# A change to a kernel

A Trainium2 kernel in raw Bass. Each change is traced through the code before it is run; then its result is given, and at the end why.

## The inputs

From the reference program:

~~~python
D_MODEL = 1024
BATCH = 1
SEQ = 256
DEPTH = 2
GRID_W = 64
CTX_LEN = 256
RMS_EPS = 1e-6
ROPE_BASE = 10000.0
FNET_GROUPS = 4
FNET_GROUP_DIM = 64
FNET_WIDTH = FNET_GROUPS * FNET_GROUP_DIM
NA_HEADS = 12
NA_HEAD_DIM = 64
NA_WIDTH = NA_HEADS * NA_HEAD_DIM
NA_KH = 8
NA_KW = 16
NA_KEYW = 2 * NA_KW
NA_NCB = GRID_W // NA_KW
AB_IN = FNET_WIDTH + 3 * NA_WIDTH
AB_OUT = FNET_WIDTH + NA_WIDTH
RET_HEADS = 4
RET_DK = D_MODEL // RET_HEADS
RET_DV = 2 * RET_DK
RET_QK = RET_HEADS * RET_DK
RET_V = RET_HEADS * RET_DV
RET_IN = 2 * RET_QK + 2 * RET_V
RET_CHUNK = 128
N_EXPERTS = 16
N_GROUPS = 4
EXPERTS_PER_GROUP = N_EXPERTS // N_GROUPS
TOP_K = 2
D_EXPERT = D_MODEL // 2
DEPTH_2 = 1
EPS = 1e-6
ATTN_GROUPS = ((128, 1), (512, 4), (2048, 16))
N_GROUPS_2 = 3
HEADS_PER_GROUP = 8
HEAD_DIM = 64
ATTN_WIDTH = HEADS_PER_GROUP * HEAD_DIM
N_ATTN_HEADS = N_GROUPS_2 * HEADS_PER_GROUP
ATTN_QKV_COLS = N_GROUPS_2 * 3 * ATTN_WIDTH
NUM_BUCKETS = 32
REL_MAX_DISTANCE = 1024
def setup_inputs(seed=0):
    out = dict(first_inputs(seed))
    for name, value in second_inputs(seed + 1).items():
        if name != "x":
            out[name + "_2"] = value
    return out
def setup_inputs(seed=0):
    import zlib
    import numpy as np
    out = dict(_drawn_inputs(seed))
    spreads = {}
    factors = {'na_rpb': 8.0,
     'norm_w_2': 3.946,
     'q_norm_w_2': 8.0,
     'k_norm_w_2': 8.0,
     'rel_bias_2': 3.478,
     'lb_fwd_2': 3.077,
     'lb_bwd_2': 3.207,
     'hg_norm_w_2': 8.0}
    for name, (base, spread) in spreads.items():
        noise = np.random.default_rng([zlib.crc32(name.encode()), seed]).standard_normal(out[name].shape)
        drawn = base * np.exp(spread * noise) if base else spread * noise
        out[name] = jnp.asarray(drawn.astype(out[name].dtype))
    for name, factor in factors.items():
        out[name] = (out[name] * factor).astype(out[name].dtype)
    return out
~~~

## The kernel

This version passes the check below. Parts that the changes do not touch are left out, as marked.

~~~python
from contextlib import ExitStack
import numpy as np
import concourse.bass as bass
from concourse import mybir
F32 = mybir.dt.float32
BF16 = mybir.dt.bfloat16
F32R = mybir.dt.float32r
I32 = mybir.dt.int32
U32 = mybir.dt.uint32
ALU = mybir.AluOpType
ACT = mybir.ActivationFunctionType
AX = mybir.AxisListType
P = 128
D = 1024
KT = D // P
SEQ = 256
T = 2 * SEQ
CTX, LAT = slice(0, SEQ), slice(SEQ, T)
# ... lines 19 to 28 left out
HD = 64
# ... lines 30 to 63 left out
def columns(*parts):
    at, out = 0, {}
    for name, n in parts:
        out[name] = slice(at, at + n)
        at += n
    return out, at
CST, CST_N = columns(("ident", P), ("ones", P), ("ones64", P), ("flip", P), ("flip64", P), ("tri", P), ("iota", P), ("tie", 16), ("tok", 8), ("row1", 16), ("fold", 16))
# ... lines 71 to 83 left out
def constants():
# ... lines 85 to 87 left out
    cst[:, CST["ident"]] = np.eye(P)
    cst[:, CST["ones"]] = 1
    same64 = i128[:, None] // HD == i128[None] // HD
    cst[:, CST["ones64"]] = same64
    cst[:, CST["flip"]] = np.eye(P)[::-1]
    cst[:, CST["flip64"]] = same64 * (i128[:, None] % HD + i128[None] % HD == HD - 1)
# ... lines 94 to 101 left out
    same = (i128[:, None] // 64 == i128[None] // 64)
    ca[:, CA["dft64"]] = np.concatenate([np.tile(np.cos(w64), (2, 2)) * same, np.tile(np.sin(w64), (2, 2)) * same], 1)
    w256 = 2 * np.pi * (np.outer(np.arange(256), np.arange(256)) % 256) / 256
    tiles = lambda m: m.reshape(2, P, SEQ).transpose(1, 0, 2).reshape(P, 2 * SEQ)
# ... lines 106 to 139 left out
def build(nc, w_all, h0, smalls, rpb, cst_d, ca_d, cb_d, cc_d, sel_d, toep_d, xtok_d, y_d, out_d):
    ctx = ExitStack()
    with ctx:
# ... lines 143 to 146 left out
        ps = ctx.enter_context(nc.psum_tensor("ps", [P, 8, 512], F32))
# ... lines 148 to 163 left out
        inv_rms = sb("inv_rms", T)
        tiny = sb("tiny", 64)
        eps_col, eps2_col = tiny[:, 32:33], tiny[:, 34:35]
# ... lines 167 to 184 left out
        def area(at, cols):
            assert at + cols <= 30400
            return arena[:, at:at + cols]
        def area_r(at, cols):
            assert at + cols <= 30400
            return arena_r[:, at:at + cols]
        ident = cst[:, CST["ident"]]
# ... lines 192 to 196 left out
        mod_rows = [area(at, 512).rearrange("p (k t) -> p k t", k=2) for at in (28352, 28864)]
# ... lines 198 to 213 left out
        mix_w = [area_r(at, 1024) for at in (13312, 14336, 15360, 25728, 26752)]
# ... lines 215 to 221 left out
        xtok = area(0, 4096).rearrange("p (t c) -> p t c", t=4)
        slots = area(4096, 4096).bitcast(BF16).rearrange("p (t e s) -> p t e s", t=4, e=EXPERTS)
        xg = area(8192, 2048).rearrange("p (b c) -> p b c", b=2)
        es = area(10240, 1024).rearrange("p (b f) -> p b f", b=2)
        eh = area(11264, 1024).rearrange("p (b f) -> p b f", b=2)
        ey = area(12288, 2048).rearrange("p (b c) -> p b c", b=2)
        ehT_hi, ehT_lo = (area_r(at, 512).rearrange("p (k s) -> p k s", k=4) for at in (0, 512))
        cg = area(0, 8192).rearrange("p (w t c) -> p w t c", w=2, t=4)
        rt = area(14336, 1024)
        rt_cols = area(8192, 512)
        rt2 = area(15360, 512)
        qR = area(0, 2048).rearrange("p (h ab t) -> p h ab t", h=4, ab=2)
        kR = area(2048, 4096).rearrange("p (h ab t) -> p h ab t", h=4, ab=2)
        vR = area(6144, 8192).rearrange("p (t c) -> p t c", t=4)
        gR = area(14336, 4096).rearrange("p (m t) -> p m t", m=16)
        cb = area(18432, CB_N)
        decayT = area(21504, 2048).rearrange("p (b k t) -> p b k t", b=2, k=4)
        scoreT = area(23552, 2048).rearrange("p (b k t) -> p b k t", b=2, k=4)
        oR = area(25600, 1024).rearrange("p (m t) -> p m t", m=4)
        sqR = area(26624, 1024).rearrange("p (m t) -> p m t", m=4)
        rope_t = area(27648, 2048).rearrange("p (b h t) -> p b h t", b=2, h=4)
        irR = area(29696, SEQ)
        reto_x = reto_xs[:, :].rearrange("p (m t) -> p m t", m=16)
        reto_lo = reto_los[:, :].rearrange("p (m t) -> p m t", m=16)
        reto_w = [area_r(at, 1024) for at in range(4096, 14336, 1024)]
        dec_t = area(29952, 128)
        ret_x = [area_r(at, 2048).rearrange("p (k t) -> p k t", k=KT) for at in (23552, 25600)]
        ret_xx = area_r(23552, 4096).rearrange("p (s k t) -> p s k t", s=2, k=KT)
        ret_w = [area_r(at, 1024) for at in (14336, 15360, 16384, 17408, 22528, 23552, 24576)]
        z1 = area(0, 12288).rearrange("p (s h t) -> p s h t", s=6, h=8)
        z1m = area(0, 12288).rearrange("p (m t) -> p m t", m=48)
        zf = z1[:, 0:2]
        q_b, g_b, zgA, zgB = z1[:, 2], z1[:, 3], z1[:, 4], z1[:, 5]
        ib = area(12288, 2048).rearrange("p (t c) -> p t c", t=2)
        lf = area(14336, 4096).rearrange("p (d h t) -> p d h t", d=2, h=8)
        bc = area(18432, 4096).rearrange("p (d h t) -> p d h t", d=2, h=8)
        cc = area(22528, CC_N)
        pt_b = area(24576, 1024).rearrange("p (b j i) -> p b j i", b=2, j=2)
        sq_b = area(25600, 512).rearrange("p (b t) -> p b t", b=2)
        fac = area(26624, 320).rearrange("p (d n h c) -> p d n h c", d=2, n=5, h=8)
        fac_b = area(26944, 160).rearrange("p (n h c) -> p n h c", n=5, h=8)
        ones_at = area(30304, 16)
        r8 = inv_rms[0:HG, 0:SEQ]
        L1K, L2K, L2Q, L3K, L3Q = range(5)
        heads = lambda at: area(at, 1024).rearrange("p (h x) -> p h x", h=HG)
        level = [[hT[:, :, 0:P], heads(27648), heads(28672), hT[:, :, P:SEQ], heads(0)],
                 [heads(1024), heads(3072), heads(4096), heads(2048), heads(5120)]]
        decs = area(27104, 128).rearrange("p (d h c) -> p d h c", d=2, h=8)
        lbt = area(27232, 128)
        toep = area(29696, 512)
        mrg = inv_rms[:, SEQ:2 * SEQ]
        z_x = XT_lo[:, :, CTX]
        z2 = area(14336, 7168).rearrange("p (m t) -> p m t", m=28)
        v2 = area(21504, 3072).rearrange("p (g t c) -> p g t c", g=3, t=2)
        bias2 = [area(at, 1536).rearrange("p (e x) -> p e x", e=2) for at in (0, 1536, 3072, 24576)]
        probs2 = [area(at, 1536).rearrange("p (e x) -> p e x", e=2) for at in (12288, 27648, 26112)]
# ... lines 278 to 284 stand in the diff
        fullest = ctx.enter_context(nc.sbuf_tensor("fullest", [P, 1], I32))
        tok_bf = ctx.enter_context(nc.sbuf_tensor("tok_bf", [P, 8], BF16))
        ld_h2 = sem("ld_h2")
        ld_cst, ld_sm, ld_h, ld_rpb, ld_ca, ld_cb, ld_cc = map(sem, (
            "ld_cst", "ld_sm", "ld_h", "ld_rpb", "ld_ca", "ld_cb", "ld_cc"))
        ld_sel = [sem(f"ld_sel{i}") for i in range(2)]
        ld_bias2 = [sem(f"ld_bias2{j}") for j in range(4)]
        w_full = [sem(f"w_full{j}") for j in range(SLOTS)]
        w_free = [sem(f"w_free{j}") for j in range(SLOTS)]
        c2_ready, mod_ready, tick_ready = sem("c2_ready"), sem("mod_ready"), sem("tick_ready")
        nm_sq, nm_ms, nm_std, nm_tmp, nm_x = map(sem, ("nm_sq", "nm_ms", "nm_std", "nm_tmp", "nm_x"))
        nm_lo, dw_hi, dw_lo, dw_used = map(sem, ("nm_lo", "dw_hi", "dw_lo", "dw_used"))
        res_done = sem("res_done")
        dve_step = sem("dve_step")
        mx_mm, mx_ev = sem("mx_mm"), sem("mx_ev")
        fn_mm, fn_ev = sem("fn_mm"), sem("fn_ev")
        bias_ready = sem("bias_ready")
        sx_s, sx_neg, sx_e, sx_p, sx_t, sx_c, sx_o, sx_ev = map(sem, (
            "sx_s", "sx_neg", "sx_e", "sx_p", "sx_t", "sx_c", "sx_o", "sx_ev"))
        MIX_UNITS = 22
        rt_mm, rt_sig, gate_ready, gT_mm, gT_ev, gb_mm, gb_ev = map(sem, (
            "rt_mm", "rt_sig", "gate_ready", "gT_mm", "gT_ev", "gb_mm", "gb_ev"))
        up1, up3, silu_rdy, gated_rdy, hid_rdy, dn_mm, dn_free = map(sem, (
            "up1", "up3", "silu_rdy", "gated_rdy", "hid_rdy", "dn_mm", "dn_free"))
        xt_mm, xt_ev, x_st, sel_rdy, pos_mm, full_rdy, slots_rdy, ix_mm, ix_rdy = map(sem, (
            "xt_mm", "xt_ev", "x_st", "sel_rdy", "pos_mm", "full_rdy", "slots_rdy", "ix_mm", "ix_rdy"))
        f_x, f_xa, f_xd, f_u1, f_u3, f_s, f_h, f_ht, f_he, f_d, f_ya, f_hh, f_cmb, f_cT = map(sem, (
            "f_x", "f_xa", "f_xd", "f_u1", "f_u3", "f_s", "f_h", "f_ht", "f_he", "f_d", "f_ya", "f_hh", "f_cmb", "f_cT"))
        f_c = sem("f_c")
        hi_rdy, lo_rdy, split_used, mr_mm, mr_ev, mt_mm, mt_ev = map(sem, (
            "hi_rdy", "lo_rdy", "split_used", "mr_mm", "mr_ev", "mt_mm", "mt_ev"))
        xg_ld, y_st = ([[sem(f"{n}{i}{j}") for j in range(2)] for i in range(2)] for n in ("xg_ld", "y_st"))
        c_ld = [sem(f"c_ld{i}") for i in range(3)]
        rp_mm, rp_ev, rope_done, lg_ready, dk_arg, dk_exp, nm_part, rs_mm, rs_rdy, ro_mm, ro_ev, rn_mm, rn_std, rn_rdy = \
            map(sem, ("rp_mm", "rp_ev", "rope_done", "lg_ready", "dk_arg", "dk_exp", "nm_part", "rs_mm", "rs_rdy",
                      "ro_mm", "ro_ev", "rn_mm", "rn_std", "rn_rdy"))
        xo_hi = sem("xo_hi")
        z1_mm, z1_ev, ib_mm, ib_ev = map(sem, ("z1_mm", "z1_ev", "ib_mm", "ib_ev"))
        f_rdy, lf_rdy, b_rdy, e_rdy = map(sem, ("f_rdy", "lf_rdy", "b_rdy", "e_rdy"))
        lv_rdy, gs_mm, pt_rdy, ho_mm, ho_ev, go_rdy, hn_mm, hn_std, hb_mm, hg_done = map(sem, (
            "lv_rdy", "gs_mm", "pt_rdy", "ho_mm", "ho_ev", "go_rdy", "hn_mm", "hn_std", "hb_mm", "hg_done"))
        lb_e, lb_s, tz_mm, tz_rdy, tz_st = map(sem, ("lb_e", "lb_s", "tz_mm", "tz_rdy", "tz_st"))
        z2_mm, z2_ev = map(sem, ("z2_mm", "z2_ev"))
        qn_mm, qn_std, qn_rcp, qn_bc, qn_done = map(sem, ("qn_mm", "qn_std", "qn_rcp", "qn_bc", "qn_done"))
        ya_mm, ya_ev, yb_mm, yb_ev, yo_mm, yo_ev, out_done = map(sem, (
            "ya_mm", "ya_ev", "yb_mm", "yb_ev", "yo_mm", "yo_ev", "out_done"))
        def slot(n, pattern=None, **kw):
            s = ring[:, (n % SLOTS) * BLK:(n % SLOTS + 1) * BLK]
            return s.rearrange(pattern, **kw) if pattern else s
        DW_MIX, DW_MO, DW_RET, DW_RETO, DW_Z, DW_LAST = 4, 24, 32, 80, 96, 96 + 96
        LO_MO, LO_RET, LO_RETO, LO_Z, LO_G, LO_AT, LO_ZG = 8, 16, 32, 36, 44, 52, 56
        NORM_AT = [0, KT, 2 * KT, 4 * KT, 5 * KT, 6 * KT, 7 * KT]
        NORM_COLS = [(0, T), (0, T), (0, T), (SEQ, T), (SEQ, T)]
        ROUTER_K = [(0, 2, 4, 6, 1, 3, 5, 7), range(KT)]
        def squares_of(i):
            if i == 1:
                return area(0, 4096).rearrange("p (k t) -> p k t", k=KT)
            return XT[:, :, CTX] if i == 4 else XT[:, :, slice(*NORM_COLS[i])]
# ... lines 343 to 348 left out
        def na_q(seg, q):
            return slice(seg * SEQ + q * P, seg * SEQ + (q + 1) * P)
        def half(h):
            return slice(HD * (h % 2), HD * (h % 2) + HD)
# ... lines 353 to 369 left out
        def mix_half(j):
            return j % 4, slice(4 * (j // 4), 4 * (j // 4) + 4)
# ... lines 372 to 376 left out
        mo_w = [area_r(at, 1024).rearrange("p (k m) -> p k m", k=KT) for at in (13312, 14336, 15360, 11264, 12288)]
# ... lines 378 to 394 left out
        def last_hi(p):
            if p < 8 and p % 6 < 2:
                return XT_lo[:, :, SEQ + p % 6 * P:SEQ + p % 6 * P + P]
            at = 1024 * (p % 4 - 2) if p in (2, 3) else 1024 * (p - 2) if p < 6 else 1024 * (p % 4)
            if 12 <= p < 16:
                at = (12288, 26112, 27648, 4608)[p - 12]
            return area_r(at, 1024).rearrange("p (k m) -> p k m", k=4 if 8 <= p < 12 else KT)
# ... lines 402 to 434 left out
        def z_piece(p):
            if p < 8:
                return B_IB + p // 4, p % 4, True, area_r((18432 if p < 4 else 14336) + 1024 * (p % 4), 1024)
            if p < 56:
                at = 8192 + 1024 * (p % 4)
                if p >= 40 and p % 4 < 2 or p >= 48:
                    at = 24576 + 1024 * (p % 2)
                return B_Z1 + (p - 8) // 4, p % 4, False, area_r(at, 1024)
# ... lines 443 to 544 left out
        def _(pe):
# ... lines 546 to 569 left out
            def mod_cols_of(a, bank, after=1):
# ... lines 571 to 573 left out
                at = 8 * (after - 1)
                for c in range(4):
                    last = nc.tensor.matmul(ps[:, bank, at + 2 * c:at + 2 * c + 2], rows_of(a)[:, c // 2, c % 2 * P:(c % 2 + 1) * P],
# ... lines 577 to 590 left out
            def norm_after(layer, k):
                if layer == 0:
                    norm_sum(2, k)
                else:
                    norm_sum(4, k, weight=sum_w[:, k:k + 1].broadcast_to([P, P]))
# ... lines 596 to 610 left out
            def router(layer):
# ... lines 612 to 621 left out
                def turn_tokens(tt):
                    if tt >= 2:
                        pe.wait_ge(xt_ev, 4 * layer + tt - 1)
                    for k in range(KT):
                        last = nc.tensor.transpose(ps[:, 1 + 2 * (tt % 2) + k // 4, (k % 4) * P:(k % 4 + 1) * P],
                                                   XT[:, k, t0 + tt * P:t0 + (tt + 1) * P], ident)
# ... lines 628 to 654 left out
            def spread_gates(layer):
# ... lines 656 to 658 left out
                for tt in tts:
                    last = nc.tensor.matmul(ps[0:16, 1, tt * P:(tt + 1) * P], rt[:, tt * 16:tt * 16 + 16], ident,
# ... lines 661 to 671 left out
            def routed(layer):
# ... lines 673 to 696 left out
                def turn_rows(e, j, half_e, first):
# ... lines 698 to 701 left out
                    for k in range(KT):
                        last = nc.tensor.transpose(ps[:, k // 4, (k % 4) * P:(k % 4 + 1) * P],
                                                   xg[:, j, k * P:(k + 1) * P], ident)
                    last.then_inc(f_x, 1)
                def turn_hidden(j, c2):
                    for k in (2 * c2, 2 * c2 + 1):
                        last = nc.tensor.transpose(ps[:, 4, k * P:(k + 1) * P], eh[:, j, k * P:(k + 1) * P], ident)
                    last.then_inc(f_ht, 1)
                def turn(e, j, first, last_e, half_e):
# ... lines 711 to 735 left out
                    for k in range(4):
# ... lines 737 to 739 left out
                        for n in range(2):
                            cols = slice(n * 512, (n + 1) * 512)
# ... lines 742 to 764 left out
                for m in range(KT):
                    if m >= 2:
                        pe.wait_ge(f_cT, (KT - 1) * layer + m - 1)
                    for t in range(nt):
                        if m == 0:
                            pe.wait_ge(f_cmb, 4 * layer + t + 1)
                        last = nc.tensor.transpose(ps[:, m % 2, t * P:(t + 1) * P], cg[:, 0, t, m * P:(m + 1) * P], ident)
# ... lines 772 to 852 left out
            for b in range(1, 5):
# ... lines 854 to 861 left out
                if b >= 3:
                    each, first = (4, 14) if b == 3 else (2, 16)
                    for tt in range(4):
                        pe.wait_ge(mx_ev, unit - 3)
                        toks = slice(tt * P, (tt + 1) * P)
# ... lines 867 to 894 left out
            for i in range(len(NA_PAIRS) + 3):
# ... lines 896 to 908 left out
                if 0 <= i - 2 < len(NA_PAIRS):
# ... lines 910 to 914 left out
                    for e in range(2):
                        for kt in range(n):
                            last = nc.tensor.transpose(
                                ps[:, 4 + (e * n + kt) // 4, (e * n + kt) % 4 * P:((e * n + kt) % 4 + 1) * P],
                                probs0[:, u % 2, e, kt * P:(kt + 1) * P], ident)
                    last.then_inc(sx_t, 1)
                if i >= 3:
# ... lines 922 to 927 left out
                    for kt in range(n):
                        for e in range(2):
                            h = 2 * hp + e
                            last = nc.tensor.matmul(ps[half(e), 6 + u % 2, 0:P], Vt[:, kt, h * HD:(h + 1) * HD],
# ... lines 932 to 957 left out
            for b in range(12):
                n = B_RET + b
                for m in range(4):
# ... lines 961 to 963 left out
                    if b in RET_V:
                        toks = slice(m % 2 * P, m % 2 * P + P)
# ... lines 966 to 1045 left out
            def z_rows(p, k, tt, out):
                toks = slice(tt * P, tt * P + P)
# ... lines 1048 to 1069 left out
                    release(B_Z1 + u // 2)
            pe.wait_ge(ld_cc, 16)
            nc.tensor.matmul(ps[0:24, 6, 0:511], sm[0:BUCKETS, SM["rel_bias"]], cc[0:BUCKETS, CC["minus_hot"]],
                             start=True, stop=True).then_inc(tz_mm, 1)
            pe.wait_ge(z1_ev, 24)
            def gla_scores(h):
                if h >= 2:
                    pe.wait_ge(pt_rdy, h - 1)
                A, B = h % 2, 2 + h % 2
                def part(c, n, at, width, keys, queries, bank=A):
                    p0 = CH * (c % 4)
                    return nc.tensor.matmul(ps[p0:p0 + CH * n, bank, at:at + width], keys, queries, start=True, stop=True)
                for d in range(2):
                    for c in range(NCH):
                        t = slice(c * CH, (c + 1) * CH)
                        if d == 0:
                            part(c, 1, c // 4 * SEQ + c * CH, CH, bc[:, d, h, t], lf[:, d, h, t])
                        else:
                            part(c, 1, c // 4 * CH, CH, bc[:, d, h, t], lf[:, d, h, t], B)
                for i in range(4):
                    for d in range(2):
                        k, q = 2 * i + d, 2 * i + 1 - d
                        part(k, 1, k // 4 * SEQ + q * CH, CH, level[d][L1K][:, h, i * CH:(i + 1) * CH],
                             lf[:, d, h, q * CH:(q + 1) * CH])
                for j in range(2):
                    for d in range(2):
                        pair = slice(64 * j, 64 * j + 64)
                        part(2 * d, 2, j * SEQ + j * P + 64 * (1 - d), 64, level[d][L2K][:, h, pair], level[d][L2Q][:, h, pair])
                for d in range(2):
                    last = part(0, 4, d * SEQ + (1 - d) * P, P, level[d][L3K][:, h], level[d][L3Q][:, h])
                last.then_inc(gs_mm, 1)
            def gla_square(h):
                pe.wait_ge(ho_ev, h + 1)
                nc.tensor.matmul(ps[0:HG, 6, 0:SEQ], ones_at[:, 7 - h:15 - h], sq_b[:, h % 2],
                                 start=(h == 0), stop=(h == HG - 1)).then_inc(hn_mm, 1)
            def gla_spread(i):
                pe.wait_ge(hn_std, 2)
                if i:
                    pe.wait_ge(hg_done, i)
                for e in range(2):
                    last = nc.tensor.matmul(ps[:, 6, e * SEQ:(e + 1) * SEQ], ident[0:HG, 2 * i + e:2 * i + e + 1].broadcast_to([HG, P]),
                                            r8, start=True, stop=True)
                last.then_inc(hb_mm, 1)
            pe.wait_ge(tz_rdy, 1)
            pe.wait_ge(lv_rdy, 1)
            gla_scores(0)
            for h in range(HG):
                if h + 1 < HG:
                    gla_scores(h + 1)
                pe.wait_ge(pt_rdy, h + 1)
                if h >= 2:
                    pe.wait_ge(go_rdy, h - 1)
                chain(ps[:, 4 + h % 2, 0:SEQ],
                      [(ib[:, j, h * P:(h + 1) * P], pt_b[:, h % 2, j]) for j in range(2)]).then_inc(ho_mm, 1)
                if h:
# ... lines 1125 to 1148 stand in the diff
                    u = 2 * b + hf
                    if u >= 6:
                        pe.wait_ge(z2_ev, u - 5)
                    if b < 7:
                        for m in range(2):
                            if 1 <= 2 * u + m <= 4:
                                gla_spread(2 * u + m - 1)
                            elif 2 * u + m == 5:
                                pe.wait_ge(hg_done, 4)
# ... lines 1158 to 1168 stand in the diff
                            p = 4 * b + k // 2
                            if hf == 0 and k % 2 == 0:
                                pe.wait_ge(dw_lo, DW_Z + 56 + p + 1)
                            last = z_rows(56 + p, k, hf, ps[:, u % 6, :])
                            if hf == 1 and k % 2 == 1 and k < KT - 1:
                                last.then_inc(dw_used, 1)
                        last.then_inc(z2_mm, 1)
                release(B_Z2 + b)
            pe.wait_ge(qn_done, 12)
            pe.wait_ge(z2_ev, 20)
            def last_tile(p, out, x_hi, x_lo, first_x=None, tile=slice(0, P)):
                w, w2 = last_hi(p), last_part(p, ring_r)
                pe.wait_ge(dw_lo, DW_LAST + p + 1)
                n = 4 if 8 <= p < 12 else KT
                for k in range(n):
                    if first_x is not None:
                        pe.wait_ge(nm_lo, first_x + k + 1)
                    last = three_terms(out, w[:, k, tile], w2[:, k, tile], x_hi[:, k], x_lo[:, k], k == 0, k == n - 1)
                return last
            def gated_tile(m):
                if m >= 4:
                    pe.wait_ge(yb_ev, m - 3)
                if m == 0:
                    pe.wait_ge(sx_neg, AT0 + len(AT_PAIRS))
                last_tile(m, ps[:, m % 4, 0:SEQ], g_hi, g_lo, LO_G if m == 0 else None).then_inc(yb_mm, 1)
                if m % 4 == 3:
                    release(B_PB + m // 4)
            for i in range(len(AT_PAIRS) + 3):
                if i < len(AT_PAIRS):
                    hp, q = AT_PAIRS[i]
                    if i:
                        pe.wait_ge(sx_neg, AT0 + i)
                    for g in range(AT_G):
                        for e in range(2):
                            last = nc.tensor.matmul(ps[:, 2 * e + g // 2, (g % 2) * SEQ:(g % 2 + 1) * SEQ],
                                                    z2[half(e), 4 + 8 * g + hp, q * P:(q + 1) * P],
                                                    z2[half(e), 8 + 8 * g + hp, :], start=True, stop=True)
                    last.then_inc(sx_s, 1)
                if i >= 3:
                    u = i - 3
                    hp, q = AT_PAIRS[u]
                    pe.wait_ge(sx_c, AT0 + u + 1)
                    if u:
                        pe.wait_ge(sx_ev, AT0 + u)
                    for kt in range(6):
                        for e in range(2):
                            h = 2 * hp + e
                            last = nc.tensor.matmul(ps[half(e), 7, 0:P],
                                                    v2[:, kt // 2, kt % 2, h * HD:(h + 1) * HD],
                                                    probsT2[:, (6 * e + kt) * P:(6 * e + kt + 1) * P],
                                                    start=(kt == 0), stop=(kt == 5))
                    last.then_inc(sx_o, 1)
                if 0 <= i - 2 < len(AT_PAIRS):
                    u = i - 2
                    pe.wait_ge(sx_p, AT0 + u + 1)
                    for t in range(12):
                        last = nc.tensor.transpose(ps[:, 4 + t // 4, t % 4 * P:(t % 4 + 1) * P],
                                                   probs2[u % 3][:, t // 6, t % 6 * P:(t % 6 + 1) * P], ident)
# ... lines 1227 to 1233 left out
            for m in range(8):
                if m >= 3:
                    pe.wait_ge(ya_ev, m - 2)
                last_tile(8 + m // 2, ps[:, 4 + m % 3, 0:SEQ], at_hi, at_lo, LO_AT if m == 0 else None,
                          slice(m % 2 * P, m % 2 * P + P)).then_inc(ya_mm, 1)
# ... lines 1239 to 1243 left out
        def _(act):
# ... lines 1245 to 1251 left out
            def table(func):
                nc.scalar.activation(tiny[:, 36:37], eps_col, func)
# ... lines 1254 to 1256 left out
            def norm_root(i):
                a, b = NORM_COLS[i]
                act.wait_ge(nm_ms, i + 1)
                nc.scalar.activation(inv_rms[:, 0:b - a], ps[:, 7, 0:b - a], ACT.Sqrt, bias=eps2_col if i == 4 else eps_col,
                                     scale=1.0 / D).then_inc(nm_std, 1)
            def norm_roots(layer):
                norm_root(2 * layer + 2)
                if layer == 1:
                    act.wait_ge(nm_ms, 6)
                    nc.scalar.activation(inv_rms[:, LAT], ps[:, 6, 0:SEQ], ACT.Sqrt, bias=eps_col, scale=1.0 / D).then_inc(nm_std, 1)
            def norm_hi(i, k, seg, n, to, both=False):
# ... lines 1268 to 1270 left out
                for dst in (to[:, k], part)[:2 if both else 1]:
                    last = nc.scalar.activation(dst, part, ACT.Identity, scale=gains[:, i, k, seg:seg + 1],
                                                bias=modc[:, i // 2, 24 * (i % 2) + k, seg:seg + 1])
                last.then_inc(nm_x, 1)
            def norm_out(i):
                a, b = NORM_COLS[i]
                act.wait_ge(mod_ready, i + 2)
                for n, k in enumerate(ROUTER_K[i // 2]):
                    act.wait_ge(nm_tmp, NORM_AT[i] + n + 1)
                    for seg in range(1) if i == 1 and k % 2 else range(a // SEQ, 2):
                        part = XT[:, k, seg * SEQ:(seg + 1) * SEQ]
                        last = nc.scalar.activation(part, part, ACT.Identity, scale=gains[:, i, k, seg:seg + 1],
                                                    bias=modc[:, i // 2, 24 * (i % 2) + k, seg:seg + 1])
# ... lines 1284 to 1307 left out
            def routed(layer):
# ... lines 1309 to 1365 left out
                table(ACT.Sqrt)
# ... lines 1367 to 1420 left out
            table(ACT.Sqrt)
# ... lines 1422 to 1430 left out
            for k in range(KT):
                act.wait_ge(mod_ready, 1 + k // 4)
                act.wait_ge(nm_tmp, k + 1)
                for seg in range(2):
                    toks = slice(seg * SEQ, (seg + 1) * SEQ)
                    last = nc.scalar.activation(mix_x[:, k, toks], XT[:, k, toks], ACT.Identity, scale=gains[:, 0, k, seg:seg + 1],
                                                bias=modc[:, 0, k, seg:seg + 1])
# ... lines 1438 to 1447 left out
            for u in range(22):
# ... lines 1449 to 1457 left out
                nc.scalar.activation(dst, ps[:, u % 4, 0:(256 if 14 <= u < 18 else 512)], ACT.Copy,
                                     scale=0.125 if 2 <= u < 8 else 1.0).then_inc(mx_ev, 1)
# ... lines 1460 to 1485 left out
            for i in range(len(NA_PAIRS) + 2):
# ... lines 1487 to 1494 left out
                if i < len(NA_PAIRS):
# ... lines 1496 to 1499 left out
                    for e in range(2):
                        last = nc.scalar.activation(probs0[:, i % 2, e, 0:nk], ps[:, 2 * (i % 2) + e, 0:nk], ACT.Exp,
                                                    bias=stat[:, 8 * i + e:8 * i + e + 1],
# ... lines 1503 to 1513 left out
            table(ACT.Sqrt)
# ... lines 1515 to 1540 left out
            def decays(h):
# ... lines 1542 to 1545 left out
                nc.scalar.activation(decayT[:, h % 2, 0:2].rearrange("p k t -> p (k t)"), cb[:, CB["ctx_f"]], ACT.Exp,
                                     scale=dec_t[:, 48 + h:49 + h])
                nc.scalar.activation(rope_t[:, h % 2, 0:2].rearrange("p k t -> p (k t)"), cb[:, CB["ctx_b"]], ACT.Exp,
                                     scale=dec_t[:, 52 + h:53 + h]).then_inc(dk_exp, 1)
# ... lines 1550 to 1577 left out
            for h in range(RET_H):
# ... lines 1579 to 1591 left out
                nc.scalar.activation(irR, ps[:, 4, 0:SEQ], ACT.Sqrt, bias=eps_col, scale=1.0 / 512).then_inc(rn_std, 1)
# ... lines 1593 to 1602 left out
            reto_rows(3)
            for p in range(6, 10):
                reto_split(p)
            table(ACT.Sqrt)
            for m in range(KT):
                act.wait_ge(*((rp_ev, 48 + m + 1) if m < KT - 1 else (res_done, 3)))
                norm_square(3, m)
                if m < 6:
                    reto_split(10 + m)
            norm_root(3)
            norm_out(3)
            router(1)
            by_load(act, 1, routed, dense)
            for k in range(KT):
                act.wait_ge(nm_tmp, NORM_AT[4] + k + 1)
                nc.scalar.activation(z_x[:, k], XT[:, k, LAT], ACT.Copy).then_inc(nm_x, 1)
            for p in range(4, 12):
                z_split(p)
            act.wait_ge(lb_s, 1)
            nc.scalar.activation(lbt[:, 48:80], lbt[:, 16:48], ACT.Exp).then_inc(lb_e, 1)
            funcs = (ACT.Sigmoid, ACT.Sigmoid, ACT.Copy, ACT.Silu, ACT.Sigmoid, ACT.Sigmoid)
            for u in range(4):
                act.wait_ge(ib_mm, u + 1)
                nc.scalar.activation(ib[:, u % 2, (u // 2) * 512:(u // 2 + 1) * 512], ps[:, u, :], ACT.Copy).then_inc(ib_ev, 1)
            for u in range(24):
                act.wait_ge(z1_mm, u + 1)
                nc.scalar.activation(z1m[:, 2 * u:2 * u + 2], ps[:, (u + 4) % 6, :].rearrange("p (m t) -> p m t", m=2),
                                     funcs[u // 4]).then_inc(z1_ev, 1)
                for p in (12 + 2 * u, 13 + 2 * u):
                    if p < 56:
                        z_split(p)
                if u in (8, 9):
                    act.wait_ge(f_rdy, u - 7)
                    nc.scalar.activation(lf[:, u - 8], zf[:, u - 8], ACT.Ln).then_inc(lf_rdy, 1)
                if u in (12, 13):
                    act.wait_ge(b_rdy, u - 11)
                    nc.scalar.activation(lf[:, u - 12], bc[:, u - 12], ACT.Exp)
                    nc.scalar.activation(bc[:, u - 12], bc[:, u - 12], ACT.Exp, scale=-1.0).then_inc(e_rdy, 1)
            z_split(56)
            for h in range(HG):
                act.wait_ge(ho_mm, h + 1)
                if h >= 2:
                    act.wait_ge(hn_mm, h - 1)
                nc.scalar.activation(sq_b[:, h % 2], ps[:, 4 + h % 2, 0:SEQ], ACT.Square).then_inc(ho_ev, 1)
                if h >= HG - 2:
                    z_split(57 + h - (HG - 2))
            act.wait_ge(hn_mm, HG)
            nc.scalar.activation(r8, ps[0:HG, 6, 0:SEQ], ACT.Sqrt, bias=eps_col[0:HG], scale=1.0 / P).then_inc(hn_std, 1)
            for p in range(59, 61):
                z_split(p)
            for u in range(20):
                act.wait_ge(z2_mm, u + 1)
                src = ps[:, u % 6, :]
                if u < 2:
                    nc.scalar.activation(z2[:, 2 * u:2 * u + 2], src.rearrange("p (m t) -> p m t", m=2), ACT.Silu).then_inc(z2_ev, 1)
# ... lines 1658 to 1664 stand in the diff
                for p in (range(61 + 2 * u, 63 + 2 * u) if u < 14 else range(0)):
                    z_split(p)
                if 4 <= u < 12:
                    act.wait_ge(hg_done, HG // 2)
                    nc.scalar.activation(g_hi[:, u - 4], g_b[:, u - 4], ACT.Copy).then_inc(xo_hi, 1)
                if u in (14, 16):
                    for p in range(89 + 4 * ((u - 14) // 2), 93 + 4 * ((u - 14) // 2)):
# ... lines 1672 to 1679 stand in the diff
                    act.wait_ge(w_full[n % SLOTS], 16 * (n // SLOTS + 1))
                act.wait_ge(*last_free(p))
                nc.scalar.activation(last_hi(p), last_part(p, ring), ACT.Copy).then_inc(dw_hi, 1)
            def attended_hi(hp):
                act.wait_ge(sx_ev, AT0 + 2 * hp + 2)
                nc.scalar.activation(at_hi[:, hp], z2[:, hp], ACT.Copy).then_inc(xo_hi, 1)
            last_split(0)
            last_split(1)
            for i in range(len(AT_PAIRS) + 2):
                if i >= 3:
                    act.wait_ge(sx_t, AT0 + i - 2)
                    if i >= 4:
                        act.wait_ge(sx_o, AT0 + i - 3)
                    nc.scalar.activation(probsT2, ps[:, 4:7, :].rearrange("p b k -> p (b k)"), ACT.Copy).then_inc(sx_c, 1)
                if i < len(AT_PAIRS):
                    act.wait_ge(sx_neg, AT0 + i + 1)
                    for e in range(2):
                        p2 = probs2[i % 3][:, e]
                        last = nc.scalar.activation(p2, p2, ACT.Exp, scale=-1.0, bias=stat2[:, 8 * i + e:8 * i + e + 1],
                                                    accum_out=stat2[:, 8 * i + 2 + e:8 * i + 3 + e])
                    last.then_inc(sx_e, 1)
                if i in (5, 7, 9):
                    attended_hi((i - 5) // 2)
                if i >= len(AT_PAIRS):
                    last_split(i - len(AT_PAIRS) + 2)
            act.wait_ge(sx_t, AT0 + len(AT_PAIRS))
            act.wait_ge(sx_o, AT0 + len(AT_PAIRS) - 1)
            nc.scalar.activation(probsT2, ps[:, 4:7, :].rearrange("p b k -> p (b k)"), ACT.Copy).then_inc(sx_c, 1)
            last_split(4)
            last_split(5)
            attended_hi(3)
            for p in range(6, 16):
                last_split(p)
            for m in range(8):
                act.wait_ge(yb_ev, KT + m + 1)
                nc.scalar.activation(zg_hi[:, m], zgA[:, m], ACT.Copy).then_inc(xo_hi, 1)
                if m % 2:
                    last_split(16 + m // 2)
        @block.vector
        def _(dve):
            steps = [0]
            def link(ins):
                steps[0] += 1
                ins.then_inc(dve_step, 1)
                dve.wait_ge(dve_step, steps[0])
            def mods_out(a, bank, at=0):
                dve.wait_ge(mt_mm, 12 if a == 10 else a + 1)
                layer, m = a // 12, 4 * (MOD_ORDER[a] if a < 4 else a % 12)
                nc.vector.tensor_tensor(modc[:, layer, m:m + 4], ps[:, bank, at:at + 8].rearrange("p (m s) -> p m s", s=2),
                                        sm[:, SM["ada_b"]][:, 48 * layer + m:48 * layer + m + 4].unsqueeze(2).broadcast_to([P, 4, 2]),
                                        ALU.add).then_inc(mt_ev, 1)
                if a in (1, 3):
                    dve.wait_ge(mt_ev, a + 1)
                    half_k = slice(m - 8, m - 4)
                    nc.vector.scalar_tensor_tensor(
                        gains[:, 0, half_k], modc[:, 0, m:m + 4], 1.0,
                        sm[:, SM["norm_g"]][:, half_k].unsqueeze(2).broadcast_to([P, 4, 2]), ALU.add, ALU.mult
                    ).then_inc(mod_ready, 1)
                elif a % 6 == 3:
                    dve.wait_ge(mt_ev, a + 1)
                    n = a // 6
                    nc.vector.scalar_tensor_tensor(
                        gains[:, n], modc[:, layer, m - 4:m + 4], 1.0,
                        sm[:, SM["norm_g"]][:, KT * n:KT * (n + 1)].unsqueeze(2).broadcast_to([P, KT, 2]), ALU.add, ALU.mult
                    ).then_inc(mod_ready, 1)
            def norm(i):
                a, b = NORM_COLS[i]
                r = inv_rms[:, 0:b - a]
                dve.wait_ge(nm_std, i + 1)
                if i in (2, 4):
                    r = inv_rms[:, (LAT, CTX)[i // 4]]
# ... lines 1751 to 1781 left out
            def rank(src, out, q):
                bj = src.unsqueeze(2).broadcast_to([P, q, 4, 4])
                bi = src.unsqueeze(3).broadcast_to([P, q, 4, 4])
                gt = rt[:, 192:192 + 16 * q].rearrange("p (q i j) -> p q i j", q=q, i=4)
                eq = rt[:, 448:448 + 16 * q].rearrange("p (q i j) -> p q i j", q=q, i=4)
                tie = cst[:, CST["tie"]].unsqueeze(1).broadcast_to([P, q, 16])
# ... lines 1788 to 1793 left out
            def router(layer):
# ... lines 1795 to 1803 left out
                link(nc.vector.tensor_tensor(biased.rearrange("p (t e) -> p t e", t=nt), scores.rearrange("p (t e) -> p t e", t=nt),
                                             sm[:, SM["router_b"]].unsqueeze(1).broadcast_to([P, nt, 16]), ALU.add))
# ... lines 1806 to 1811 left out
                nc.vector.tensor_tensor(v3(rk), v3(rk), grk.unsqueeze(2).broadcast_to([P, q, 4]), ALU.mult).then_inc(sel_rdy, 1)
# ... lines 1813 to 1816 left out
                nc.vector.tensor_tensor(rt[:, 0:16 * nt].rearrange("p (t e) -> p t e", t=nt), val.rearrange("p (t e) -> p t e", t=nt),
                                        den.unsqueeze(2).broadcast_to([P, nt, 16]), ALU.mult).then_inc(gate_ready, 1)
# ... lines 1819 to 1824 left out
            def routed(layer):
# ... lines 1826 to 1833 left out
                at, val, top = rt2[:, 0:n16], rt2[:, 64:64 + n16], rt2[:, 128:128 + n16]
                tmp, tmp2 = rt2[:, 192:192 + n16], rt2[:, 256:256 + n16]
                rmax, rsum, gmax, gmin = (rt2[:, 320 + 8 * j:320 + 8 * j + nt] for j in range(4))
                link(nc.vector.scalar_tensor_tensor(at, ps[:, 5, 0:n16], 1.0, chosen, ALU.add, ALU.mult))
                link(nc.vector.tensor_scalar(at, at, -1.0, None, ALU.add))
                def hot(t, a, b):
                    shape = [P, b - a, P]
                    return nc.vector.tensor_tensor(slots[:, t, a:b], cst[:, CST["iota"]].unsqueeze(1).broadcast_to(shape),
                                                   at[:, 16 * t + a:16 * t + b].unsqueeze(2).broadcast_to(shape), ALU.is_equal)
# ... lines 1843 to 1856 left out
                link(nc.vector.tensor_tensor(te(tmp), te(ps[:, 5, 0:n16]), cst[:, CST["row1"]].unsqueeze(1).broadcast_to([P, nt, 16]), ALU.add))
# ... lines 1858 to 1861 left out
                link(nc.vector.tensor_tensor(te(top), te(val), rmax.unsqueeze(2).broadcast_to([P, nt, 16]), ALU.is_equal))
# ... lines 1863 to 1880 left out
                def gate_half(e, j, c2):
                    cols = slice(c2 * 256, c2 * 256 + 256)
# ... lines 1883 to 1977 left out
            link(nc.vector.memset(pick, 0.0))
            for e in range(2):
                nc.vector.memset(pick[half(e), 46 + e:47 + e], 1.0)
            nc.vector.memset(c2s[:, :], 0.0)
            nc.vector.memset(eps2_col, EPS * EPS)
            nc.vector.memset(eps_col, EPS).then_inc(tick_ready, 1)
# ... lines 1984 to 1989 left out
            link(nc.vector.reciprocal(inv_rms[:, 0:T], inv_rms[:, 0:T]))
            dve.wait_ge(ld_h, 16)
            dve.wait_ge(ld_h2, 16)
            def scaled(k):
                nc.vector.tensor_tensor(XT[:, k], hT[:, k], inv_rms[:, 0:T], ALU.mult).then_inc(nm_tmp, 1)
# ... lines 1995 to 2036 left out
            for q in range(2):
                b = bias_na[:, q].rearrange("p h (r c) -> p (h r) c", c=GRID_W)
                shape = [P, NA_H * ROWS, GRID_W]
                link(nc.vector.tensor_tensor(b, b, ca[:, CA["keep"]].unsqueeze(1).broadcast_to(shape), ALU.mult))
                bias_rdy = nc.vector.tensor_tensor(b, b, ca[:, CA["shut"]].unsqueeze(1).broadcast_to(shape), ALU.add)
# ... lines 2042 to 2105 left out
            for k in range(KT + 1):
                if k < KT:
                    nc.vector.tensor_tensor(XT[:, k, LAT], hT[:, k, LAT], inv_rms[:, LAT], ALU.mult).then_inc(nm_tmp, 1)
# ... lines 2109 to 2113 left out
            link(nc.vector.reciprocal(inv_rms[:, CTX], inv_rms[:, CTX]))
            for k in range(KT):
                nc.vector.tensor_tensor(XT[:, k, CTX], hT[:, k, CTX], inv_rms[:, CTX], ALU.mult).then_inc(nm_tmp, 1)
# ... lines 2117 to 2130 left out
            cos = cb[:, CB["rcos"]].unsqueeze(1).broadcast_to([P, 4, SEQ])
            sin = cb[:, CB["rsin"]].unsqueeze(1).broadcast_to([P, 4, SEQ])
# ... lines 2133 to 2179 left out
            for h in range(RET_H):
# ... lines 2181 to 2194 left out
                link(nc.vector.tensor_tensor(g, g, irR.unsqueeze(1).broadcast_to([P, 4, SEQ]), ALU.mult))
# ... lines 2196 to 2214 left out
            for k in range(KT + 1):
                if k < KT:
                    nc.vector.scalar_tensor_tensor(XT[:, k, LAT], hT[:, k, LAT], final_w[:, k:k + 1], inv_rms[:, CTX],
# ... lines 2218 to 2224 left out
            link(nc.vector.reciprocal(inv_rms[:, LAT], inv_rms[:, LAT]))
            for k in range(KT):
                last = nc.vector.scalar_tensor_tensor(hT[:, k, LAT], hT[:, k, LAT], final_g[:, k:k + 1], inv_rms[:, LAT],
                                                      ALU.mult, ALU.mult)
            link(last)
            def gla_decay(d):
                dve.wait_ge(z1_ev, 4 * (d + 1))
                for h in range(HG):
                    at = 8 * d + h
                    last = nc.vector.tensor_scalar(zf[:, d, h], zf[:, d, h], tiny[:, at:at + 1], lbt[:, 112 + at:113 + at],
# ... lines 2235 to 2244 left out
                    last = nc.vector.tensor_tensor_scan(bc[:, d, h, ::step], cc[:, CC["runs"]], lf[:, d, h, ::step], 0.0,
                                                        ALU.mult, ALU.add)
# ... lines 2247 to 2271 left out
            def gla_levels(d):
                K, Q = (x.rearrange("p h (c t) -> p h c t", t=CH) for x in (bc[:, d], lf[:, d]))
                by4 = lambda n: (fac[:, 0] if d == 0 else fac_b)[:, n].unsqueeze(3).broadcast_to([P, HG, 4, CH])
# ... lines 2275 to 2278 left out
                for n, x, first in ((L2K, bc, 2 * d), (L2Q, lf, 2 - 2 * d)):
# ... lines 2280 to 2282 left out
                    last = nc.vector.tensor_tensor(to, of, by.unsqueeze(3).broadcast_to([P, 2 * HG, 2, CH]), ALU.mult)
# ... lines 2284 to 2286 left out
            v16 = lambda at: lbt[:, at:at + 16].rearrange("p (d h) -> p d h", d=2)
# ... lines 2288 to 2317 left out
            for h in range(HG):
# ... lines 2319 to 2325 left out
                link(nc.vector.tensor_tensor(
                    mrg.rearrange("p (k c t) -> p k c t", k=2, c=4),
                    ps[:, 2 + h % 2, 0:2 * CH].rearrange("p (k t) -> p k t", k=2).unsqueeze(2).broadcast_to([P, 2, 4, CH]),
                    cc[:, CC["mask_b"]].rearrange("p (c t) -> p c t", c=4).unsqueeze(1).broadcast_to([P, 2, 4, CH]), ALU.mult))
# ... lines 2330 to 2351 left out
            dve.wait_ge(qn_std, 1)
            nc.vector.reciprocal(rr2, rr2).then_inc(qn_rcp, 1)
# ... lines 2354 to 2428 left out
def weight_blocks(w, rows, cols):
    k, m = w.shape
    b = w.reshape(k // rows, rows // P, P, m // cols, cols)
    return b.transpose(0, 3, 2, 1, 4).reshape(-1, P, rows // P * cols)
def kernel(**inputs):
# ... lines 2434 to 2463 left out
    rows = lambda v: np.broadcast_to(v.reshape(1, -1), (P, v.size))
# ... lines 2465 to 2468 left out
    smalls = np.concatenate([
        c2, columns_of(a["ada_b"].reshape(-1)), columns_of(a["norm_g"].reshape(-1)), columns_of(a["final_norm_g"]),
        columns_of(a["norm_w_2"].reshape(-1)),
        a["router_w"].reshape(KT, P, 16).transpose(1, 0, 2).reshape(P, KT * 16), rows(a["router_b"]),
        rows(a["ret_decay"]), np.tile(a["q_norm_w_2"][0].T, (2, 1)), np.tile(a["k_norm_w_2"][0].T, (2, 1)), lb,
# ... lines 2474 to 2487 left out
~~~

## The check

Each version is built for the chip and then run in the instruction-level simulator with its race detector on. The run must end, and the outputs must be finite and agree with the reference within bounds. A version can fail by a data race, a semaphore race, a deadlock, NaN or inf, wrong values, a read of memory that it has not written, or a refusal by the build. The simulator fills memory that was never written with NaN and refuses most reads of bytes that still belong to an earlier tile. The race detector takes semaphore waits and drains, with what follows from them, as order. Queue order serves between TensorE's matmuls and transposes, except in the row-tile case below; on another engine it does not order a compute instruction's write after an earlier compute instruction's read, whatever the distance. It also counts as data races, when nothing orders them, two engines on one PSUM bank and 32-partition quadrant, reads included; two matmuls from different row tiles of one tiling mode into one bank and quadrant; and two Pool instructions in which different Q7 cores both read or both write the same 16 partitions, the cores being counted from each operand's start partition. A wait on an engine's compute instruction covers its earlier compute instructions. Most reads of SBUF or PSUM bytes last written under another tensor's name are refused, padding included.

## Change 1, to the kernel above

~~~diff
--- before.py
+++ after.py
@@ -278,7 +278,7 @@
         sq2 = area(4608, 1024).rearrange("p (b t) -> p b t", b=2)
         pick = area(30208, 96)
         probsT2 = area(4608, 1536)
-        rr2 = inv_rms[0:48, 0:SEQ]
+        rr2 = inv_rms[:, 0:SEQ]
         stat2 = inv_rms[:, SEQ:2 * SEQ]
         slot_tok = ctx.enter_context(nc.sbuf_tensor("slot_tok", [P, EXPERTS], I32))
         tok_row = ctx.enter_context(nc.sbuf_tensor("tok_row", [P, 8], I32))
@@ -1125,24 +1125,25 @@
                     gla_square(h - 1)
             gla_square(HG - 1)
             pe.wait_ge(go_rdy, HG)
-            def sum_heads(v):
-                pe.wait_ge(z2_ev, v + 3)
+            def sum_heads(r):
+                pe.wait_ge(z2_ev, 2 * r + 4)
                 for m in range(2):
-                    i = 2 * v + m
-                    last = nc.tensor.matmul(ps[0:48, 6, 0:SEQ], pick[:, 46 - 2 * i:94 - 2 * i], sq2[:, v % 2, m * SEQ:(m + 1) * SEQ],
-                                            start=(i == 0), stop=(i == 23))
+                    for b2 in range(2):
+                        j, at = 2 * (r % 2) + b2, 4 * (r // 2) + 2 * m
+                        last = nc.tensor.matmul(ps[32 * j:32 * j + 32, 6, 0:SEQ], pick[:, 46 - at:78 - at],
+                                                sq2[:, b2, m * SEQ:(m + 1) * SEQ], start=(at == 0), stop=(at == 10))
                 last.then_inc(qn_mm, 1)
             def spread_heads(v):
                 if v == 0:
                     pe.wait_ge(qn_rcp, 1)
                 else:
                     pe.wait_ge(qn_done, v)
+                rows = slice(32 * (v % 4), 32 * (v % 4) + 32)
                 for m in range(2):
-                    i = 2 * v + m
                     for e in range(2):
+                        i = rows.start + 4 * (v // 4) + 2 * m + e
                         last = nc.tensor.matmul(ps[half(e), 6, m * SEQ:(m + 1) * SEQ],
-                                                ident[0:48, 2 * i + e:2 * i + e + 1].broadcast_to([48, HD]), rr2,
-                                                start=True, stop=True)
+                                                ident[rows, i:i + 1].broadcast_to([32, HD]), rr2[rows], start=True, stop=True)
                 last.then_inc(qn_bc, 1)
             for b in range(10):
                 for hf in range(2):
@@ -1158,11 +1159,11 @@
                             pe.wait_ge(dw_lo, DW_Z + 56 + 2 * u + m + 1)
                             last = z_tile(56 + 2 * u + m, ps[:, u % 6, m * SEQ:(m + 1) * SEQ])
                         last.then_inc(z2_mm, 1)
-                        if u >= 3:
-                            sum_heads(u - 3)
+                        if u >= 4 and u % 2 == 0:
+                            sum_heads((u - 4) // 2)
                     else:
                         if u == 14:
-                            sum_heads(11)
+                            sum_heads(5)
                         for k in range(KT):
                             if u >= 15 and k % 3 == 1 and 3 * (u - 15) + k // 3 < 12:
                                 spread_heads(3 * (u - 15) + k // 3)
@@ -1658,7 +1659,7 @@
                 elif u < 14:
                     nc.scalar.activation(z2[:, 2 * u:2 * u + 2], src.rearrange("p (m t) -> p m t", m=2), ACT.Copy)
                     if u >= 4:
-                        act.wait_ge(qn_mm, u - 3)
+                        act.wait_ge(qn_mm, (u - 4) // 2 + 1)
                     nc.scalar.activation(sq2[:, u % 2], src, ACT.Square).then_inc(z2_ev, 1)
                 else:
                     nc.scalar.activation(v2[:, (u - 14) // 2, u % 2], src, ACT.Copy).then_inc(z2_ev, 1)
@@ -1672,8 +1673,8 @@
                         if p < 96:
                             z_split(p)
                 if u == 13:
-                    act.wait_ge(qn_mm, 12)
-                    nc.scalar.activation(rr2, ps[0:48, 6, 0:SEQ], ACT.Sqrt, bias=eps_col[0:48], scale=1.0 / HD).then_inc(qn_std, 1)
+                    act.wait_ge(qn_mm, 6)
+                    nc.scalar.activation(rr2, ps[:, 6, 0:SEQ], ACT.Sqrt, bias=eps_col, scale=1.0 / HD).then_inc(qn_std, 1)
             def last_split(p):
                 n = B_PB + p // 4 if p < 8 else B_PA if p < 12 else B_WO + (p - 12) // 4
                 if p % 4 == 0:
~~~

### Trace

1. The hunks, in order.
 - `rr2` grows from `inv_rms[0:48, 0:SEQ]` to all 128 partitions.
 - `sum_heads(v)`, 12 calls of two matmuls into `ps[0:48, 6]`, becomes `sum_heads(r)`, 6 calls of four matmuls into `ps[32j:32j+32, 6, 0:256]`. It touches `pick`, `sq2`, `z2_ev` and `qn_mm`.
 - `spread_heads(v)` contracts over 32 rows, `ident[rows, ...]` and `rr2[rows]`, instead of 48. It writes bank 6.
 - The calls move to even u from 4 to 12 (r = 0..4), and to u = 14 (r = 5).
 - On ACT, the wait before writing `sq2` becomes `(u - 4) // 2 + 1`, and the final wait becomes 6. The Sqrt covers 128 partitions.

2. Which tile lands in which row? Call r reads both buffers of `sq2`. Buffer b2 holds the squares of u = 2r+2+b2, because ACT writes `sq2[:, u % 2]` and 2r+2 is even. With v = u-2 = 2r+b2, j = 2(r%2)+b2 equals v%4, and r//2 equals v//4.
 - r=0: v=0 goes to quadrant 0 and v=1 to quadrant 1, rows 0..3 of each.
 - r=3: v=6 and 7, quadrants 2 and 3, at = 4 and 6.
 - r=5: v=10 and 11, quadrants 2 and 3, at = 8 and 10.
 
 `pick` has ones at column 46 for the lower half and 47 for the upper. In `pick[:, 46 - at:78 - at]` those are output rows at and at+1. The slice runs from 36:68 (at=10) to 46:78 (at=0), inside 96 columns. Head e of tile m is therefore in row 32(v%4)+4(v//4)+2m+e. The spread reads `i = rows.start + 4 * (v // 4) + 2 * m + e`, the same row. The mapping agrees.

3. Do the four accumulations disturb each other? Each quadrant has `start` only at at=0: r=0 for quadrants 0 and 1, r=1 for quadrants 2 and 3, with m=0. Each has `stop` at at=10, in r=4 and r=5. Every quadrant gets at = 0, 2, 4, 6, 8, 10 once. The Trainium skill's PSUM page says that on trn2 a first matmul clears bits over the bank in the written quadrants only, so r=1 opening quadrants 2 and 3 leaves the open sums of 0 and 1 alone. All 32 rows of a quadrant are output by its first matmul, rows 12..31 as zeros from the zero columns of `pick`, so no row is left unwritten or stale.

4. Are the 32-column outputs and 32-row operands legal? The sums have K=128 and start at output partition 0, 32, 64 or 96. `part` already has `p0 = CH * (c % 4)`, the same output form. In the spread both operands start at `rows.start`, again 0, 32, 64 or 96, with 32 rows. The Trainium skill's TensorE page lists these four starts for row tiles. The output is 64 partitions at 0 or 64. Row start 96 on inputs is the least exercised form among the printed lines; the page allows it, so it closes there.

5. Row tiles: can two spreads from different row tiles meet in bank 6? Spread 0 uses rows 0..31 and spread 1 rows 32..63, both writing all quadrants of bank 6, so queue order does not serve. For v > 0 there is `pe.wait_ge(qn_done, v)`, placed before the matmuls. The DVE lines that raise `qn_done` are left out, but they consume the spread announced by `qn_bc`, whose increment is on the last matmul of spread v-1, and that protocol is unchanged. Inside one spread all four matmuls have the same row tile. In the sums all matmuls use the full 128 rows, so only column tiles differ. Spread 0 follows `qn_rcp`, which follows the ACT read, which follows all sums. No pair is unordered.

6. Is `sq2` read only after it is written? `pe.wait_ge(z2_ev, 2 * r + 4)`: `z2_ev` rises once per u, so for r=0 value 4 means u=0..3 are done, squares of u=2 and 3 included. For r=3 value 10 means u=8 and 9. For r=5 value 14 means u=12 and 13. Is it overwritten early? ACT at u=4 and 5 waits for `qn_mm` 1, the last matmul of r=0. At u=6 and 7 it waits for 2, and at u=12 and 13 for 5. Each covers the call that read the previous pair. Both directions hold.

7. Does the slower release close a cycle?
 - PE u=4 issues its tiles, raises `z2_mm` to 5, then r=0 waits for `z2_ev` 4. ACT u=2 and u=3 take no `qn_mm` wait, so this arrives.
 - PE u=6 needs the low part of piece 69. ACT splits 69 at its u=4, after `qn_mm` 1, already issued at PE u=4.
 - PE u=8 needs piece 73, split at ACT u=6 after `qn_mm` 2, from PE u=6. That call waits for `z2_ev` 6, ACT u=5, which needs `qn_mm` 1.
 - PE u=13 needs piece 83, split at ACT u=11 after `qn_mm` 4, from PE u=10.
 - PE u=14 calls r=5 before its rows and waits for `z2_ev` 14. ACT u=13 needs `qn_mm` 5, from PE u=12, whose wait is for `z2_ev` 12, ACT u=11.
 - ACT after u=13 waits for 6, which r=5 gives.
 
 The bodies of `z_split` and its DVE partner are left out. Their pieces and releases are unaltered, and no printed wait on `qn_mm` keeps an old value.

8. Bank 6 before the sums: `gla_spread` filled it up to tile 4, and tile 5 (u=2) has `pe.wait_ge(hg_done, 4)`. The first sum is at u=4, later on PE, so the DVE reads are finished. The projection outputs use `u % 6`, banks 0..5. After the sums, ACT's 128-partition read follows `qn_mm` 6, whose carrier is the last matmul, with nothing in bank 6 until `qn_rcp`. The attention transposes, reaching bank 6, come after `qn_done` 12. No bank conflict follows.

9. The wider `rr2`: partitions 48..127 of `inv_rms[:, 0:SEQ]` are newly overwritten. Earlier readers there are the DVE normalisations, whose printed uses stand before the head loop. ACT waits for `qn_mm` 6, PE raised it after `hg_done` 4, and a wait on an engine's compute instruction covers its earlier compute instructions. `r8` sits in the first 8 partitions; its PE readers precede the sums. `stat2` and `mrg` occupy columns 256..511 and do not overlap. The name of the tensor is the same.

10. Could an unused row produce NaN? Rows 12..31 of a quadrant hold 0, so Sqrt gives sqrt(1e-6) = 1e-3, with `eps_col` set on all partitions, and `reciprocal(rr2, rr2)` gives 1000. `ident` multiplies that by 0 in the spread. Everything is finite, and the reciprocal reads only rows that ACT wrote, after `qn_std` 1. The scale stays 1/HD.

11. Weighing: mapping, groups, buffer reuse, wait values and the widened buffer all close. The riskiest new access is the spread from four different row tiles into one bank, closed by `pe.wait_ge(qn_done, v)`. The remaining doubt is left-out lines that might count `qn_mm`, and the builder's view of operands starting at partition 96. The forecast is that the version passes.

Verdict before the run: it passes the check (chance of passing: 85 in 100).

### Result

The version passed the check. It also gave the right result on a Trainium2 chip.

## Why change 1 passed

A near version failed with a data race:

~~~text
PsumBankConflict: PSUM bank conflict (core 0): PE WRITE(ps) and the earlier PE WRITE(ps) both use PSUM bank 6, partitions 0-31, and nothing orders them: the earlier instruction is PE instruction #9129 and engine PE is only synchronized with PE instructions through #9101. PSUM collision: two Tensor Engine matmuls from different row tiles (stationary operands at SBUF partitions 0 and 32, tiling mode 32x64) write the same PSUM bank quadrant (partitions 0-63 and 0-63) without ordering. The PE array runs different row tiles of one tiling mode concurrently; on trn2 this is NRT error 1004 (PSUM_COLLISION) at 4 or more fp32 columns per matmul and silently wrong sums at 1-2 columns.
[cut]
~~~

From that version to this one:

~~~diff
--- before.py
+++ after.py
@@ -1128,7 +1128,9 @@
             def sum_heads(r):
                 pe.wait_ge(z2_ev, 2 * r + 4)
-                for j in range(4):
-                    last = nc.tensor.matmul(ps[32 * j:32 * j + 32, 6, 0:SEQ], pick[:, 46 - 2 * r:78 - 2 * r],
-                                            sq2[:, j // 2, j % 2 * SEQ:(j % 2 + 1) * SEQ], start=(r == 0), stop=(r == 5))
+                for m in range(2):
+                    for b2 in range(2):
+                        j, at = 2 * (r % 2) + b2, 4 * (r // 2) + 2 * m
+                        last = nc.tensor.matmul(ps[32 * j:32 * j + 32, 6, 0:SEQ], pick[:, 46 - at:78 - at],
+                                                sq2[:, b2, m * SEQ:(m + 1) * SEQ], start=(at == 0), stop=(at == 10))
                 last.then_inc(qn_mm, 1)
             def spread_heads(v):
@@ -1137,11 +1139,10 @@
                 else:
                     pe.wait_ge(qn_done, v)
+                rows = slice(32 * (v % 4), 32 * (v % 4) + 32)
                 for m in range(2):
-                    r, j = v // 2, 2 * (v % 2) + m
-                    rows = slice(32 * j, 32 * j + 32)
                     for e in range(2):
+                        i = rows.start + 4 * (v // 4) + 2 * m + e
                         last = nc.tensor.matmul(ps[half(e), 6, m * SEQ:(m + 1) * SEQ],
-                                                ident[rows, 32 * j + 2 * r + e:32 * j + 2 * r + e + 1].broadcast_to([32, HD]),
-                                                rr2[rows], start=True, stop=True)
+                                                ident[rows, i:i + 1].broadcast_to([32, HD]), rr2[rows], start=True, stop=True)
                 last.then_inc(qn_bc, 1)
             for b in range(10):
~~~

The riskiest place is `spread_heads`. It now contracts over 32 rows, so different calls use different row tiles, and all of them write bank 6. The TensorE order rule, given by the PSUM page of the Trainium skill and by the message, is that two matmuls from different row tiles of one tiling mode must not write one bank and quadrant without ordering.

Here `rows = slice(32 * (v % 4), 32 * (v % 4) + 32)` depends on v alone, so the four matmuls of one call share one row tile. Between calls stands `pe.wait_ge(qn_done, v)`, and the first call follows `qn_rcp`. For this to work, `sum_heads` must put both m halves of tile v into one quadrant, which `j, at = 2 * (r % 2) + b2, 4 * (r // 2) + 2 * m` does.

The near version had `r, j = v // 2, 2 * (v % 2) + m`. Inside one call m=0 and m=1 took different row tiles, for v=0 partitions 0 and 32, with no wait between them. For one e both write the same output partitions; even with different columns they share bank 6 and its quadrants. The message says exactly this: stationary operands at 0 and 32, mode 32x64, both writing partitions 0-63. Which call the ids belong to is not printed; v=0 is likely, though v=2 has the same starts.

The trace in hindsight. The forecast was right. Step 5 decided it: "Inside one spread all four matmuls have the same row tile", with the `qn_done` wait between calls. Steps 2 and 3 recount correctly: quadrant v%4, six `at` values from 0 to 10 per quadrant, one `start` each. Steps 6 and 7 recount too: `z2_ev` 4, 10 and 14, `qn_mm` 1, 5 and 6. Step 5 rested on left-out DVE lines for `qn_done`, and step 7 on the left-out `z_split`. The pass settles for the simulator the doubts about `qn_mm` counts and about operands at partition 96; the chip run gave the right result as well.

To carry over. When a TensorE contraction is cut to 32-row slices, list the start partition of every matmul of one tiling mode that writes the same PSUM bank and quadrant, and check that any two with different starts have a wait or an explicit drain between them, inside one loop body as well as between calls.
